# Two transformer layers mixing several attention forms, experts and feed-forward blocks

A Trainium2 kernel in Tile, and a series of changes to it. Each change is traced through the code, then its result is given.

The kernel runs two layers over 512 tokens of width 1024: `phase_a` does latent and forget-gated attention, `phase_b` routes tokens to experts, and `phase_c` does compressed, dilated and stick-breaking attention followed by an up projection. Most weights stream by DMA into `raw` tiles; `split` cuts a tile into a high and a low part, and `mm3` adds three matmuls into PSUM tiles. PSUM has three tags, `acc` with four slots and `s` and `t` with two each, every tile being 128 by 512 fp32. In `phase_c`, `qk_norm` squares a projection, sums the squares with a matmul against `bd`, and forms the inverse root `r` with `Ln` and `Exp`. Tile derives the semaphores from tile accesses, and a tile waits at its first write until its tag has a free slot.

## The inputs

The reference program's inputs, by name, type and shape:

~~~text
x: float32 [1, 512, 1024]
c: float32 [1, 1024]
positions: int32 [1, 512]
w_mod: float32 [1, 1024, 6144]
b_mod: float32 [1, 6144]
g_mix_norm: float32 [1, 1024]
w_in: float32 [1, 1024, 4008]
b_forget: float32 [1, 8]
g_q_lat: float32 [1, 256]
w_q_up: float32 [1, 256, 768]
g_kv_lat: float32 [1, 128]
w_kv_up: float32 [1, 128, 1024]
w_o_mla: float32 [1, 512, 1024]
w_o_fox: float32 [1, 512, 1024]
w_out: float32 [1, 1024, 1024]
g_ffn_norm: float32 [1, 1024]
w_router: float32 [1, 1024, 64]
b_router: float32 [1, 64]
w_exp_gate: float32 [1, 64, 1024, 256]
w_exp_up: float32 [1, 64, 1024, 256]
w_exp_down: float32 [1, 64, 256, 1024]
w_sh_gate: float32 [1, 1024, 256]
w_sh_up: float32 [1, 1024, 256]
w_sh_down: float32 [1, 256, 1024]
g_final: float32 [1024]
norm_mix_2: float32 [1, 1024]
norm_mlp_2: float32 [1, 1024]
w_in_2: float32 [1, 1024, 2956]
qk_gain_nsa_2: float32 [1, 4, 64]
qk_gain_dil_2: float32 [1, 2, 64]
cmp_pe_2: float32 [1, 2, 32, 64]
cmp_w1_2: float32 [1, 2, 2048, 128]
cmp_w2_2: float32 [1, 2, 128, 64]
w_out_2: float32 [1, 768, 1024]
w_up_2: float32 [1, 1024, 4096]
w_down_2: float32 [1, 4096, 1024]
~~~

## The kernel

This version passes the check below. Parts that the changes do not touch are left out, as marked.

~~~python
import math
from contextlib import ExitStack
import numpy as np
import concourse.bass as bass
import concourse.tile as tile
from concourse import mybir
from concourse.bass import ds
from concourse._compat import with_exitstack
F32 = mybir.dt.float32
F32R = mybir.dt.float32r
BF = mybir.dt.bfloat16
I32 = mybir.dt.int32
U32 = mybir.dt.uint32
AF = mybir.ActivationFunctionType
OP = mybir.AluOpType
AX = mybir.AxisListType
T, D, NCH = 512, 1024, 4
KC = D // 128
NEG = -1e30
EPS = 1e-6
def const_table():
    p = np.arange(128)
# ... lines 23 to 44 left out
    def __init__(self, hi, lo):
        self.hi, self.lo = hi, lo
class Kern:
    def __init__(self, ctx, tc, I, out):
        self.ctx, self.tc, self.nc, self.I, self.out = ctx, tc, tc.nc, I, out
        self.keep = ctx.enter_context(tc.tile_pool(name="keep", bufs=1))
        self.wp = ctx.enter_context(tc.tile_pool(name="wp", bufs=1))
        self.ps = ctx.enter_context(tc.tile_pool(name="ps", bufs=1, space=bass.MemoryType.PSUM))
    RAW, HALF = 2048, 1024
    NHI, NLO = 3, 3
    def raw(self, n):
        return self.rp.tile([128, self.RAW], F32, name="raw", bufs=self.nraw)[:, :n]
    def hilo(self, n):
        hi = self.wp.tile([128, self.HALF], F32R, name="whi", bufs=self.NHI)[:, :n]
        lo = self.wp.tile([128, self.HALF], F32R, name="wlo", bufs=self.NLO)[:, :n]
        return hi, lo
    def acc(self, name="acc"):
        return self.ps.tile([128, 512], F32, name=name, tag="acc", bufs=4)
    def sps(self, name="s"):
        return self.ps.tile([128, 512], F32, name=name, tag="s", bufs=2)
    def tps(self, name="t"):
        return self.ps.tile([128, 512], F32, name=name, tag="t", bufs=2)
    def split(self, src, hi, lo):
        self.nc.scalar.activation(hi, src, AF.Copy)
        self.nc.vector.tensor_tensor(lo, src, hi.bitcast(F32), op=OP.subtract)
    def order(self, a, b):
        self.tc.add_manual_dep(b.ins, a.ins.name, mybir.DependencyInfo(
            mybir.DependencyClass.NoSync, mybir.DependencyReason.DATA), reason="order")
    def load_w(self, w, c0, n, k0=0, nk=KC):
        r = self.raw(nk * n).rearrange("p (k n) -> p k n", n=n)
        self.nc.sync.dma_start(r, w.rearrange("(k p) n -> p k n", p=128)[:, k0:k0 + nk, c0:c0 + n])
        return r
    def split_w(self, r):
        _, nk, n = r.shape
        hi, lo = self.hilo(nk * n)
        hi = hi.rearrange("p (k n) -> p k n", n=n)
        lo = lo.rearrange("p (k n) -> p k n", n=n)
        self.split(r, hi, lo)
        return Split(hi, lo)
    def mm3(self, out, lh, ll, rh, rl, start, stop):
        mm = self.nc.tensor.matmul
        mm(out, lh, rh, start=start, stop=False)
        mm(out, lh, rl, start=False, stop=False)
        mm(out, ll, rh, start=False, stop=stop)
    def stream(self, w, c0, n, nk=KC, k0=0):
        r = self.load_w(w, c0, n, k0, nk)
        h = min(nk, self.HALF // n)
        parts = [self.split_w(r[:, j:j + h]) for j in range(0, nk, h)]
        class B:
            def hi(_, k, s):
                return parts[k // h].hi[:, k % h, s]
            def lo(_, k, s):
                return parts[k // h].lo[:, k % h, s]
        return B()
    def proj(self, out, wb, s, act, nk=KC, k0=0, nk_total=None):
        tot = nk_total or nk
        for k in range(nk):
            self.mm3(out, wb.hi(k, s), wb.lo(k, s), act.hi[:, k0 + k, :], act.lo[:, k0 + k, :],
                     start=(k0 + k == 0), stop=(k0 + k == tot - 1))
    def rowcast(self, dst, src_row):
        self.nc.sync.dma_start(dst, src_row.to_broadcast(dst.shape))
    def consts(self):
        nc, keep, I = self.nc, self.keep, self.I
        self.cst = keep.tile([128, 8], F32, name="cst")
        nc.sync.dma_start(self.cst, I["cst"][:, :8])
        with self.tc.tile_pool(name="cs", bufs=1) as tp:
            jp = tp.tile([128, 128], I32, name="jp")
            nc.gpsimd.iota(jp, pattern=[[1, 128]], base=0, channel_multiplier=-1)
            self.ident = keep.tile([128, 128], F32, name="ident")
            nc.vector.tensor_scalar(self.ident, jp[:, :128], 0.0, None, op0=OP.is_equal)
            self.identb = keep.tile([128, 128], BF, name="identb")
            nc.vector.tensor_copy(self.identb, self.ident)
            self.cmask = keep.tile([128, 128], BF, name="cmask")
            nc.vector.tensor_scalar(self.cmask, jp[:, :128], 0.0, NEG, op0=OP.is_gt, op1=OP.mult)
            self.before = keep.tile([128, 128], BF, name="before")
            nc.vector.tensor_scalar(self.before, jp[:, :128], 0.0, None, op0=OP.is_gt)
            self.onesb = keep.tile([128, 128], BF, name="onesb")
            nc.vector.memset(self.onesb, 1.0)
            self.ones = keep.tile([128, 128], F32, name="ones")
            nc.vector.memset(self.ones, 1.0)
        self.eps = keep.tile([128, 1], F32, name="eps")
        nc.vector.memset(self.eps, EPS)
        rows = self.keep.tile([96, 128], F32, name="rows")
# ... lines 128 to 137 left out
        self.cols = keep.tile([128, 96], F32, name="cols")
        nc.vector.tensor_copy(self.cols, pc[:, :96])
        self.cond = keep.tile([128, 8], F32, name="cond")
        self.act_last = nc.scalar.activation(self.cond, self.cols[:, :8], AF.Silu)
    def col(self, name, j):
        return self.cols[:, self.col0[name] + j:self.col0[name] + j + 1]
    def mod_first(self, pool, between):
        nc, I = self.nc, self.I
        condb = pool.tile([128, KC, 32], F32, name="condb", tag="w2k", bufs=4)
        nc.vector.tensor_copy(condb, self.cond[:, :, None].to_broadcast([128, KC, 32]))
        row = pool.tile([1, 2048], F32, name="brow", tag="o3")
# ... lines 149 to 160 left out
        sm = pool.tile([128, 512], F32, name="msm", tag="w2k", bufs=4)
# ... lines 162 to 165 left out
        mc = pool.tile([128, 4, 4], F32, name="mc")
# ... lines 167 to 188 left out
    def rsqrt(self, y, ms, t):
        v = self.nc.vector
        v.tensor_scalar(y.bitcast(I32), ms.bitcast(I32), -0.5, 1597463007.0, op0=OP.mult, op1=OP.add)
        v.tensor_scalar(ms, ms, -0.5, None, op0=OP.mult)
        for _ in range(3):
            v.tensor_tensor(t, y, y, op=OP.mult)
            v.tensor_tensor(t, t, ms, op=OP.mult)
            v.scalar_tensor_tensor(y, t, 1.5, y, op0=OP.add, op1=OP.mult)
    def rstd(self, srcs, st, scr, width=D, after=None):
        nc, n = self.nc, len(srcs)
        for j, src in enumerate(srcs):
            d = nc.scalar.activation(scr(j), src, AF.Square, accum_out=st[:, j:j + 1])
            if after is not None:
                self.order(after, d)
        ms = st[:, 0:n]
        nc.vector.tensor_scalar(ms, ms, 1.0 / width, EPS, op0=OP.mult, op1=OP.add)
        self.rsqrt(st[:, 2 * n:3 * n], ms, st[:, n:2 * n])
        return [st[:, 2 * n + j:2 * n + j + 1] for j in range(n)]
    def softmax_p(self, wk, s_ps, n):
        nc = self.nc
        st = wk.tile([128, 4], F32, name="st", tag="st", bufs=12)
        nc.vector.tensor_reduce(st[:, 1:2], s_ps[:, :n], axis=AX.X, op=OP.max, negate=True)
        P = wk.tile([128, 512], F32, name="P", tag="P", bufs=4)
        nc.scalar.activation(P[:, :n], s_ps[:, :n], AF.Exp, bias=st[:, 1:2], accum_out=st[:, 2:3])
        nc.vector.reciprocal(st[:, 3:4], st[:, 2:3])
        return P, st
    def to_pt(self, P, PT, i):
        nc = self.nc
        t = self.tps()
        for kb in range(i + 1):
            nc.tensor.transpose(t[:, kb * 128:(kb + 1) * 128], P[:, kb * 128:(kb + 1) * 128], self.ident)
        dst = PT[:, :i + 1, i * 128:(i + 1) * 128]
        src = t[:, :(i + 1) * 128].rearrange("p (k q) -> p k q", q=128)
        nc.scalar.activation(dst, src, AF.Copy)
    def causal_pair(self, wk, qs, ks, vs, o):
        nc = self.nc
        PTs = []
        for hs in range(2):
            PT = wk.tile([128, 4, 512], F32, name="PT", tag="PT", bufs=2)
# ... lines 228 to 242 left out
    def rope_pos(self, pool):
        self.pos = pool.tile([128, 512], I32, name="ri", tag="w2k", bufs=4)
        self.rowcast(self.pos, self.I["positions"])
    def rope_tables(self, pool):
        nc, pi = self.nc, self.pos
        tab = pool.tile([128, 4, 512], F32, name="rope", tag="o2")
# ... lines 249 to 257 left out
        for name, off in (("cos", 0.25), ("sin", 0.0)):
            kk = pool.tile([128, 512], F32, name="kk", tag="w2k", bufs=4)
# ... lines 260 to 274 left out
    def phase_a(self):
# ... lines 276 to 278 left out
        self.rp, self.nraw = right.enter_context(tc.tile_pool(name="ar", bufs=1, side="right")), 3
        hp = right.enter_context(tc.tile_pool(name="ah", bufs=1, side="right"))
        hT = Split(hp.tile([128, KC, T], F32R, name="hh", tag="hh"), hp.tile([128, KC, T], F32R, name="hl", tag="hl"))
        att = ExitStack()
        ap = att.enter_context(tc.tile_pool(name="aa", bufs=1, side="right"))
        def unit(name, dt=F32):
            return ap.tile([128, 2, 512], dt, name=name, tag="u4", bufs=12)
        def w2k(name):
            return ap.tile([128, 512], F32, name=name, tag="w2k", bufs=4)
# ... lines 288 to 296 left out
        NL = 424
        wr = w.rearrange("(k p) n -> p k n", p=128)
        lraw, lws = [], {}
        def lat_load(h):
            r = ap.tile([128, 4, NL], F32, name="lraw", tag="PT", bufs=2)
            nc.sync.dma_start(r[:, :, 0:416], wr[:, 4 * h:4 * h + 4, 0:416])
            nc.sync.dma_start(r[:, :, 416:424], wr[:, 4 * h:4 * h + 4, 1952:1960])
            lraw.append(r)
        def lat_w(j):
            if j not in lws:
                lws[j] = self.split_w(lraw[j // 2][:, 2 * (j % 2):2 * (j % 2) + 2])
            return lws[j]
        mc = self.mod_first(ap, lambda: (lat_load(0), lat_w(0), lat_w(1)))
        lat_load(1)
        st = ap.tile([128, 12], F32, name="xst")
# ... lines 312 to 316 left out
        scc = ap.tile([128, KC], F32, name="scc")
# ... lines 318 to 329 left out
        ql = ap.tile([128, 4, T], F32R, name="ql", tag="o0")
        kl = ap.tile([128, 4, T], F32R, name="kl", tag="o1")
# ... lines 332 to 342 left out
            def __getitem__(_, i):
                return lts[i[1] // 2][i[0], i[1] % 2, i[2]]
        lat = Lat()
        ls = ap.tile([128, 24], F32, name="ls")
# ... lines 347 to 352 left out
        bf = ap.tile([128, 8], F32, name="bf")
        self.rowcast(bf, I["b_forget"])
        lf = ap.tile([128, 4, 8], F32, name="lf")
# ... lines 356 to 360 left out
        for j, (o, jo, gn, gj) in enumerate(((qlat, 0, "g_q_lat", 0), (qlat, 1, "g_q_lat", 1), (kvlat, 0, "g_kv_lat", 0))):
# ... lines 362 to 364 left out
            f = ap.tile([128, 512], F32, name="lf_", tag="w2k", bufs=4)
# ... lines 366 to 370 left out
        t12 = ap.tile([64, 512], F32, name="t12", tag="w2k", bufs=4)
        nc.vector.tensor_tensor(t12[0:32], t[:32], cos[0:32], op=OP.mult)
        nc.vector.tensor_tensor(t12[32:64], t[:32], sin[0:32], op=OP.mult)
        sel = ap.tile([64, 96], F32, name="sel")
# ... lines 375 to 380 left out
        fb = ap.tile([128, 4, 512], F32, name="fb", tag="o3")
# ... lines 382 to 386 left out
        def forget():
            z = ap.tile([128, 4, 8], F32, name="z")
            e = ap.tile([128, 4, 8], F32, name="ze")
# ... lines 390 to 401 left out
        jp = ap.tile([128, 512], I32, name="jp", tag="w2k", bufs=4)
# ... lines 403 to 443 left out
        for pr in range(4):
# ... lines 445 to 453 left out
            for u in range(2):
# ... lines 455 to 462 left out
                t2 = ap.tile([96, 512], F32, name="t2", tag="w2k", bufs=4)
# ... lines 464 to 484 left out
        om = Split(ap.tile([128, 4, T], F32R, name="omh", tag="o0"), ap.tile([128, 4, T], F32R, name="oml", tag="o1"))
        of = Split(ap.tile([128, 4, T], F32R, name="ofh", tag="o2"), ap.tile([128, 4, T], F32R, name="ofl", tag="o3"))
        def heads_of(qt, kt, vt, pr, n, o):
            self.causal_pair(ap, [qt[pr][:n, u, :] for u in range(2)], [kt[pr][:n, u, :] for u in range(2)],
                             [lambda kb, j=pr % 2 * 2 + u: vt[pr // 2][:, kb, j * 64:(j + 1) * 64] for u in range(2)],
                             Split(o.hi[:, pr, :], o.lo[:, pr, :]))
        def mla_pair(pr):
            heads_of(q_t, k_t, v_t, pr, 96, om)
# ... lines 493 to 503 left out
        def fox_pair(pr):
            heads_of(fqt, fkt, fvt, pr, 66, of)
        gt = []
        def gates(b):
            t = unit("gt")
            gt.append(t)
            wb = self.stream(w, 1960 + b * 256, 256)
            for j in range(2):
                p = self.acc()
                self.proj(p, wb, slice(j * 128, (j + 1) * 128), hT)
                nc.scalar.activation(t[:, j, :], p, AF.Tanh, scale=0.5)
        mods = []
        for j in range(2, 6):
            acc = []
            def first(q, j=j, acc=acc):
                if not acc:
                    acc.extend(self.mod_steps(j, ap.tile([128, D], F32, name="macc")))
                acc[q]()
            mods += [lambda q=q, f=first: f(q) for q in range(4)]
        def mod_some(n):
            for _ in range(n):
                mods.pop(0)()
# ... lines 526 to 555 left out
        mg = Split(hp.tile([128, KC, T], F32R, name="mgh", tag="hh"), hp.tile([128, KC, T], F32R, name="mgl", tag="hl"))
        for b in range(4):
            wa = self.stream(I["w_o_mla"][0], b * 256, 256, nk=4)
            wf = self.stream(I["w_o_fox"][0], b * 256, 256, nk=4)
            for j in range(2):
# ... lines 561 to 565 left out
                f = ap.tile([128, 512], F32, name="mf", tag="w2k", bufs=4)
                f2 = ap.tile([128, 512], F32, name="mf2", tag="w2k", bufs=4)
# ... lines 568 to 576 left out
        with tc.tile_pool(name="wo", bufs=1, side="right") as wo:
            mgate = wo.tile([128, D], F32, name="mgate")
            for half in range(2):
# ... lines 580 to 595 left out
                for c in range(2):
                    for n in range(2):
                        s = slice(n * 512, (n + 1) * 512)
                        f = wo.tile([128, 512], F32, name="of", bufs=2)
# ... lines 600 to 603 left out
    def open_mid(self):
        self.mid = self.ctx.enter_context(self.tc.tile_pool(name="mid", bufs=1))
        self.xres = self.mid.tile([128, NCH, D], F32, name="xres")
        self.mods = ExitStack()
        mp = self.mods.enter_context(self.tc.tile_pool(name="mods", bufs=1))
        self.gff = mp.tile([128, D], F32, name="gff")
        self.shf = mp.tile([128, D], F32, name="shf")
        self.af = mp.tile([128, D], F32, name="af")
    def ffn_mod(self, pool):
        g = pool.tile([128, D], F32, name="gfn")
        self.rowcast(g, self.I["g_ffn_norm"])
        self.rowcast(self.af, self.modd[2:3, :])
        self.rowcast(self.shf, self.modd[1:2, :])
        self.rowcast(self.gff, self.modd[3:4, :])
        self.nc.vector.scalar_tensor_tensor(self.af, self.af, 1.0, g, op0=OP.add, op1=OP.mult)
    NBR = 9
    AHEAD = 2
# ... lines 621 to 639 left out
    def slot_info(self, cols, ne, base, pay, out):
        nc, ep = self.nc, self.ep
        pi = self.sps("pi")
        for j in range(ne):
            oh = ep.tile([128, NCH, 128], BF, name="oh", bufs=2)
# ... lines 645 to 650 left out
        t = ep.tile([128, 8, 8], F32, name="sli", bufs=2)
        nc.vector.tensor_copy(t[:, :ne, 0:7], v)
        t = t[:, :ne]
        a = ep.tile([128, 8, 3], F32, name="slj", bufs=2)[:, :ne]
# ... lines 655 to 661 left out
    def gather(self, xg, tok):
        return self.nc.gpsimd.indirect_dma_start(
            out=xg, out_offset=None, in_=self.h2d, in_offset=bass.IndirectOffsetOnAxis(ap=tok, axis=0),
            bounds_check=T - 1, oob_is_err=False)
    def expert_in(self, ws, xg):
        nc, ep = self.nc, self.ep
        xT = Split(ep.tile([128, KC, 128], F32R, name="xth", bufs=2), ep.tile([128, KC, 128], F32R, name="xtl", bufs=2))
# ... lines 669 to 681 left out
        hs = ep.tile([128, 256], F32, name="hs", bufs=2)
# ... lines 683 to 685 left out
    def expert_out(self, hs, ws, row, gate):
# ... lines 687 to 690 left out
        hT = ep.tile([128, 2, 128], F32, name="hT", bufs=2)
        nc.vector.tensor_copy(hT, t[:, :256].rearrange("p (j n) -> p j n", j=2))
        y = ep.tile([128, D], F32, name="y", bufs=2)
# ... lines 694 to 704 left out
    def phase_b(self):
        nc, tc, I = self.nc, self.tc, self.I
        xr = self.xres
        E = 64
        bwx = ExitStack()
        self.rp, self.nraw = bwx.enter_context(tc.tile_pool(name="bw", bufs=1)), self.NBR
        loads = {e: self.expert_loads(e) for e in range(self.AHEAD)}
        rt = bwx.enter_context(tc.tile_pool(name="rt", bufs=1))
# ... lines 713 to 715 left out
        hp = hd.enter_context(tc.tile_pool(name="bh", bufs=1, side="right"))
        hT = Split(hp.tile([128, KC, T], F32R, name="h2h"), hp.tile([128, KC, T], F32R, name="h2l"))
        for i in range(NCH):
            st = hp.tile([128, 3], F32, name="st2", bufs=2)
            h2 = hp.tile([128, D], F32, name="h2", tag="h2", bufs=2)
            scr = hp.tile([128, D], F32, name="scr2", tag="scr", bufs=1)
# ... lines 722 to 735 left out
        lg = hp.tile([64, 512], F32, name="lg")
# ... lines 737 to 740 left out
        sco = hp.tile([128, NCH, E], F32, name="sco")
        nc.scalar.activation(sco, pt[:, :256].rearrange("p (c e) -> p c e", c=NCH), AF.Sigmoid)
        br = hp.tile([128, E], F32, name="br")
        self.rowcast(br, I["b_router"])
        cho = hp.tile([128, NCH, E], F32, name="cho")
        nc.vector.tensor_tensor(cho, sco, br[:, None, :].to_broadcast([128, NCH, E]), op=OP.add)
        it = hp.tile([128, 64], I32, name="it")
        nc.gpsimd.iota(it, pattern=[[1, 64]], base=0, channel_multiplier=0)
        i64 = hp.tile([128, 64], F32, name="i64")
        nc.vector.tensor_copy(i64, it)
        g8 = hp.tile([128, NCH, 8, 8], F32, name="g8")
# ... lines 752 to 754 left out
        gs = hp.tile([128, NCH, 8], F32, name="gs")
        nc.vector.tensor_tensor(gs, g8[:, :, :, 0], g8[:, :, :, 1], op=OP.add)
        gm = hp.tile([128, NCH, 8], F32, name="gm")
        gi = hp.tile([128, NCH, 8], U32, name="gi")
        gif = hp.tile([128, NCH, 8], F32, name="gif")
# ... lines 760 to 763 left out
        gk = hp.tile([128, NCH, 8], F32, name="gk")
        g1 = hp.tile([128, NCH, 8], F32, name="g1")
# ... lines 766 to 776 left out
        em = hp.tile([128, NCH, 8], F32, name="em")
        ei = hp.tile([128, NCH, 8], U32, name="ei")
        eif = hp.tile([128, NCH, 8], F32, name="eif")
# ... lines 780 to 783 left out
        M = hp.tile([128, NCH, E], F32, name="M")
        kx = hp.tile([128, NCH, E], F32, name="kx")
        o = hp.tile([128, NCH, E], F32, name="o1", bufs=2)
# ... lines 787 to 789 left out
        for j in range(1, 6):
            o = hp.tile([128, NCH, E], F32, name="o1", bufs=2)
# ... lines 792 to 795 left out
        sm = hp.tile([128, NCH, 2], F32, name="sm")
# ... lines 797 to 800 left out
        Mb = hp.tile([128, NCH, E], BF, name="Mb")
# ... lines 802 to 808 left out
        posm = rt.tile([128, NCH, E], F32, name="posm")
# ... lines 810 to 815 left out
        cnt = rt.tile([1, E + 1], I32, name="cnt")
        nc.vector.tensor_copy(cnt[:, :E], pc[0:1, :E])
        nc.vector.tensor_reduce(cnt[:, E:E + 1], pc[0:1, :E], axis=AX.X, op=OP.max)
        pay = rt.tile([128, NCH, E, 7], BF, name="pay")
        ip = hp.tile([128, 1], I32, name="ip")
        nc.gpsimd.iota(ip, pattern=[[0, 1]], base=0, channel_multiplier=1)
        ipf = hp.tile([128, 1], F32, name="ipf")
# ... lines 823 to 833 left out
        for b in range(4):
            ib_ = hp.tile([128, 128], I32, name="iob", bufs=2)
            nc.gpsimd.iota(ib_, pattern=[[1, 128]], base=128 * b, channel_multiplier=0)
            t = rt.tile([128, 128], BF if b == 0 else F32, name=f"iota{b}")
# ... lines 838 to 840 left out
        hs = Split(hp.tile([128, 2, T], F32R, name="shh"), hp.tile([128, 2, T], F32R, name="shl"))
        sgs = []
        for j in range(2):
            p = self.acc()
            self.proj(p, wg, slice(j * 128, (j + 1) * 128), hT)
            sg = hp.tile([128, 512], F32, name="sg", tag="h2", bufs=2)
# ... lines 847 to 855 left out
        for n in range(2):
            wd = self.stream(I["w_sh_down"][0], n * 512, 512, nk=2)
            s = slice(n * 512, (n + 1) * 512)
            for c in range(NCH):
# ... lines 860 to 863 left out
                f = hp.tile([128, 512], F32, name="shf", tag="scr", bufs=1)
# ... lines 865 to 868 left out
        self.ep = ep = ex.enter_context(tc.tile_pool(name="be", bufs=1, side="right"))
        xgs = []
        for j in range(3):
            t = ep.tile([128, D], F32, name=f"xg{j}")
            nc.vector.memset(t, 0.0)
            xgs.append(t)
        tok = ep.tile([128, E], I32, name="tok")
        row = ep.tile([128, E], I32, name="row")
        gate = ep.tile([128, E], F32, name="gate")
        scat = []
        def info(b):
            s = slice(b * 8, (b + 1) * 8)
            self.slot_info(lambda j: posm[:, :, b * 8 + j], 8, 0, lambda j, c: pay[:, c, b * 8 + j, :],
                           (tok[:, s], row[:, s], gate[:, s]))
        def out(e, hs):
            d = self.expert_out(hs, loads.pop(e), row[:, e:e + 1], gate[:, e:e + 1])
            for o in scat:
                tc.declare_no_dep(d.ins, o.ins, reason="rows of the buffer are unique")
            scat.append(d)
# ... lines 888 to 903 left out
        with tc.If(mx > 128):
            with tc.For_i(0, E) as e:
                c4 = ep.tile([128, NCH], F32, name="c4")
                nc.vector.tensor_copy(c4, posm[:, :, ds(e, 1)].rearrange("p c o -> p (c o)"))
                p4 = ep.tile([128, NCH, 7], BF, name="p4")
                nc.vector.tensor_copy(p4, pay[:, :, ds(e, 1), :].rearrange("p c o f -> p (c o) f"))
                ne = nc.values_load(cnt[0:1, ds(e, 1)], min_val=0, max_val=T)
                for b in range(1, NCH):
                    with tc.If(ne > 128 * b):
                        ws = self.expert_loads(e, dyn=True)
                        o1 = ep.tile([128, 1], I32, name="o_tok")
                        o2 = ep.tile([128, 1], I32, name="o_row")
                        o3 = ep.tile([128, 1], F32, name="o_gate")
# ... lines 917 to 921 left out
        with tc.tile_pool(name="cb", bufs=1) as cp:
            gfin = cp.tile([128, D], F32, name="gfin")
            self.rowcast(gfin, I["g_final"].rearrange("(o d) -> o d", o=1))
            yv = self.yd.rearrange("(t k) d -> t k d", k=6)
            for i in range(NCH):
                yt = cp.tile([128, 6, D], F32, name="yt", bufs=2)
# ... lines 928 to 934 left out
                st = cp.tile([128, 3], F32, name="st3", bufs=2)
# ... lines 936 to 938 left out
    def norm_chunk(self, pool, i, gname, hT, after=None):
        nc = self.nc
        g0 = self.col0[gname]
        x = self.xres[:, i, :]
        xn = pool.tile([128, D], F32, name="xn", tag="xn", bufs=2)
        st = pool.tile([128, 3], F32, name="nst", bufs=2)
        rs = self.rstd([x], st, lambda j: xn, after=after)[0]
        nc.vector.tensor_scalar(xn, x, rs, None, op0=OP.mult)
        for h in range(2):
            t = self.tps()
            for k in range(4):
                kk = 4 * h + k
                nc.tensor.transpose(t[:, k * 128:(k + 1) * 128], xn[:, kk * 128:(kk + 1) * 128], self.ident)
            f = pool.tile([128, 4, 128], F32, name="nf", tag="nf", bufs=2)
            nc.vector.tensor_tensor(f, t.rearrange("p (k n) -> p k n", k=4),
                                    self.cols[:, g0 + 4 * h:g0 + 4 * h + 4, None].to_broadcast([128, 4, 128]),
                                    op=OP.mult)
            sl = (slice(None), slice(4 * h, 4 * h + 4), slice(i * 128, (i + 1) * 128))
            self.split(f, hT.hi[sl], hT.lo[sl])
    def qk_norm(self, pool, p, gcol, dst):
        nc = self.nc
        n = p.shape[-1]
        sq = pool.tile([128, 512], F32, name="qsq", tag="w2k", bufs=3)[:, :n]
        nc.scalar.activation(sq, p, AF.Square)
        tot = self.tps()
        nc.tensor.matmul(tot[:, :n], self.bd, sq, start=True, stop=True)
        r = pool.tile([128, 512], F32, name="qr", tag="w2k", bufs=3)[:, :n]
        nc.scalar.activation(r, tot[:, :n], AF.Ln, bias=self.eps, scale=1.0 / 64)
        nc.scalar.activation(r, r, AF.Exp, scale=-0.5)
        t = pool.tile([128, 512], F32, name="qt", tag="w2k", bufs=3)[:, :n]
        nc.vector.tensor_tensor(t, r, r, op=OP.mult)
        nc.scalar.activation(sq, tot[:, :n], AF.Identity, bias=self.eps, scale=1.0 / 64)
        nc.vector.scalar_tensor_tensor(t, sq, -0.5, t, op0=OP.mult, op1=OP.mult)
        nc.vector.scalar_tensor_tensor(r, t, 1.5, r, op0=OP.add, op1=OP.mult)
# ... lines 973 to 977 left out
    def phase_c(self):
# ... lines 979 to 982 left out
        self.rp, self.nraw = rx.enter_context(tc.tile_pool(name="cr", bufs=1)), 3
        right = ExitStack()
        hp = right.enter_context(tc.tile_pool(name="chp", bufs=1, side="right"))
        hT = Split(hp.tile([128, KC, T], F32R, name="c_hh", tag="hh"), hp.tile([128, KC, T], F32R, name="c_hl", tag="hl"))
        cat = hp.tile([128, 6, T], F32, name="cat")
        w = I["w_in_2"][0]
        pin = nc.scalar.preload_act_table_set("natural_log_exp_and_others")
        self.order(self.act_last, pin)
        with tc.tile_pool(name="cn", bufs=1, side="right") as np_:
            for i in range(NCH):
                self.norm_chunk(np_, i, "norm_mix_2", hT, pin)
        att = ExitStack()
        ap = att.enter_context(tc.tile_pool(name="ca", bufs=1, side="right"))
        cst = I["cst"][:, 8:8 + 22 * 512].rearrange("p (a n) -> p a n", a=22)
        def w2k(name, dt=F32):
            return ap.tile([128, 512], dt, name=name, tag="w2k", bufs=3)
        def unit(name):
            return ap.tile([128, 2, 512], F32, name=name, tag="u4", bufs=6)
        bd = self.bd = ap.tile([128, 128], F32, name="bd")
# ... lines 1002 to 1004 left out
        g = ap.tile([128, 6], F32, name="gains")
# ... lines 1006 to 1008 left out
        gq = ap.tile([128, 2], F32, name="gq")
        nc.vector.tensor_scalar(gq[:, 0:1], g[:, 0:1], 0.125, None, op0=OP.mult)
        nc.vector.tensor_scalar(gq[:, 1:2], g[:, 4:5], 0.125, None, op0=OP.mult)
        gk = ap.tile([128, 1], F32, name="gk")
# ... lines 1013 to 1015 left out
        for j in range(3):
            f = w2k("mkf")
            nc.sync.dma_start(f, cst[:, 13 + j, :])
            m = ap.tile([128, 512], BF, name=f"mk{j}")
            nc.vector.tensor_copy(m, f)
            mk.append(m)
        cm = ap.tile([128, 4, 31], F32, name="cm")
        nc.sync.dma_start(cm, I["cst"][:, 8 + 22 * 512:].rearrange("p (c n) -> p c n", c=4))
        cmb = ap.tile([128, 124], BF, name="cmb")
        nc.vector.tensor_scalar(cmb, cm.rearrange("p c n -> p (c n)"), -1.0, -NEG, op0=OP.add, op1=OP.mult)
        smask = ap.tile([128, 128], BF, name="smask")
        nc.vector.tensor_scalar(smask, self.before, -1.0, -NEG, op0=OP.add, op1=OP.mult)
        ntri = ap.tile([128, 128], F32R, name="ntri")
        nc.vector.tensor_scalar(ntri, self.before, -1.0, None, op0=OP.add)
        nones = ap.tile([128, 128], F32R, name="nones")
        nc.vector.tensor_scalar(nones, self.ones, -1.0, None, op0=OP.mult)
        def aug(t, rows):
            nc.sync.dma_start(t[64:66], rows)
        def nsa_q():
            qa = []
            wb = self.stream(w, 0, 256)
            for j in range(2):
                t = unit("qa")
                aug(t, cst[0:2, 6 + 2 * j:8 + 2 * j, :])
                p = self.acc()
                self.proj(p, wb, slice(j * 128, (j + 1) * 128), hT)
                self.qk_norm(ap, p, [gq[:, 0:1]] * 2, [t[0:64, u, :] for u in range(2)])
                qa.append(t)
            return qa
        def nsa_kv():
            N = 396
            kvt = ap.tile([128, 4, 128], F32, name="kvt")
            kvc, ksw = [ap.tile([128, 512], F32, name=n, tag="PTd", bufs=3).rearrange("p (c n) -> p c n", c=4)
                        for n in ("kvc", "ksw")]
            gt = ap.tile([128, 4, 12], F32, name="gt")
            raws = [self.load_w(w, 256, N, 4 * h, 4) for h in range(2)]
            ps = [self.acc() for _ in range(NCH)]
            for q in range(4):
                wb = self.split_w(raws[q // 2][:, 2 * (q % 2):2 * (q % 2) + 2])
                for k in range(2):
                    kk = 2 * q + k
                    for c in range(NCH):
                        cc = slice(c * 128, (c + 1) * 128)
                        self.mm3(ps[c][:, :N], hT.hi[:, kk, cc], hT.lo[:, kk, cc], wb.hi[:, k], wb.lo[:, k],
                                 kk == 0, kk == KC - 1)
            for c in range(NCH):
                nc.scalar.activation(kvc[:, c], ps[c][:, 0:128], AF.Copy)
                p4 = ps[c][:, 128:384].rearrange("p (s v d) -> p v s d", s=2, v=2)
                nc.vector.tensor_copy(ksw[:, c].rearrange("p (s d) -> p s d", s=2), p4[:, 0])
                nc.scalar.activation(kvt[:, c, 0:128].rearrange("p (s d) -> p s d", s=2), p4[:, 1], AF.Copy)
                nc.vector.tensor_scalar(gt[:, c, :], ps[c][:, 384:396], -80.0, None, op0=OP.max)
            nc.scalar.activation(gt, gt, AF.Exp, scale=-1.0)
            nc.vector.tensor_scalar(gt, gt, 1.0, None, op0=OP.add)
            nc.vector.reciprocal(gt, gt)
            ks = unit("ks")
            for j in range(2):
                nc.sync.dma_start(ks[64:66, j, :], cst[0:2, 10, :])
            t = self.tps()
            for c in range(NCH):
                nc.tensor.transpose(t[:, c * 128:(c + 1) * 128], ksw[:, c], self.ident)
            self.qk_norm(ap, t, [gk, gk], [ks[0:64, u, :] for u in range(2)])
            return kvc, kvt, gt, ks
        def nsa_cmp(kvc):
            w1 = []
            for c in range(2):
                t = ap.tile([128, 16, 128], F32, name="w1", tag="PT", bufs=2)
                nc.sync.dma_start(t, I["cmp_w1_2"][0, c].rearrange("(a p) h -> p a h", p=128))
                w1.append(t)
            misc = ap.tile([128, 512], F32, name="misc", tag="P", bufs=4)
            w2 = misc[:, 0:128].rearrange("p (c d) -> p c d", c=2)
            nc.sync.dma_start(w2, I["cmp_w2_2"][0].rearrange("c h d -> h c d"))
            per = misc[0:32, 128:256]
            nc.sync.dma_start(per, I["cmp_pe_2"][0].rearrange("c (a l) d -> (c a) (l d)", l=2))
            t = self.tps()
            nc.tensor.transpose(t[:, :32], per, self.ident[:32, :32])
            pe = misc[:, 256:288].rearrange("p (c a) -> p c a", c=2)
            nc.vector.tensor_copy(pe, t[:, :32].rearrange("p (c a) -> p c a", c=2))
            t = self.tps()
            for c in range(NCH):
                nc.tensor.transpose(t[:, c * 128:(c + 1) * 128], kvc[:, c], self.ident)
            raws = [ap.tile([128, 512], F32, name="craw", tag="P", bufs=4)[:, :496].rearrange("p (a n) -> p a n", a=16)
                    for _ in range(2)]
# ... lines 1098 to 1107 left out
            for c in range(2):
                for a in range(16):
                    nc.tensor.matmul(ph[:, c * 31:(c + 1) * 31], w1[c][:, a, :], raws[c][:, a, :],
                                     start=(a == 0 and c == 0), stop=(a == 15), skip_group_check=True)
            hid, tg = misc[:, 288:350], misc[:, 352:414]
            nc.vector.tensor_copy(hid, ph[:, :62])
            nc.scalar.activation(tg, ph[:, :62], AF.Square)
            nc.vector.tensor_scalar(tg, tg, 0.044715, 1.0, op0=OP.mult, op1=OP.add)
            nc.vector.tensor_tensor(tg, tg, hid, op=OP.mult)
            nc.vector.tensor_scalar(tg, tg, -50.0, None, op0=OP.max)
            nc.scalar.activation(tg, tg, AF.Exp, scale=-2.0 * math.sqrt(2.0 / math.pi))
            nc.vector.tensor_scalar(tg, tg, 1.0, None, op0=OP.add)
            nc.vector.reciprocal(tg, tg)
            nc.vector.tensor_tensor(hid, hid, tg, op=OP.mult)
            kc = ap.tile([128, 32], F32, name="kc")
            vc = ap.tile([31, 64], F32, name="vc")
            p = self.acc()
            nc.tensor.matmul(p[:64, :31], w2[:, 0, :], hid[:, 0:31], start=True, stop=True)
            kf = misc[:, 416:447]
            nc.vector.memset(kf, 0.0)
            nc.vector.tensor_copy(kf[0:64], p[:64, :31])
# ... lines 1129 to 1134 left out
        def block_proj(c0, b, fin):
            wb = self.stream(w, c0 + 256 * b, 256)
            for j in range(2):
                p = self.acc()
                self.proj(p, wb, slice(j * 128, (j + 1) * 128), hT)
                fin(2 * b + j, p)
        dl = [None] * 6
        def dil_fin(j, p):
            t = dl[j] = unit("dqk")
            if j < 3:
                aug(t, cst[0:2, 2 * j:2 * j + 2, :])
            else:
                for u in range(2):
                    nc.sync.dma_start(t[64:66, u, :], cst[0:2, 10, :])
            gc = gq[:, 1:2] if j < 3 else g[:, 5:6]
            self.qk_norm(ap, p, [gc, gc], [t[0:64, u, :] for u in range(2)])
        sb = [None] * 6
        def sb_fin(j, p):
            t = sb[j] = ap.tile([128, 512], F32, name=f"sqk{j}")
            nc.scalar.activation(t, p, AF.Copy, scale=0.125 if j < 3 else 1.0)
        def v_proj(c0, name):
            vt = ap.tile([128, 4, 384], F32, name=name)
            ps = [self.acc() for _ in range(NCH)]
            for h in range(2):
                wb = self.stream(w, c0, 384, nk=4, k0=4 * h)
                for k in range(4):
                    kk = 4 * h + k
                    for c in range(NCH):
                        cc = slice(c * 128, (c + 1) * 128)
                        self.mm3(ps[c][:, :384], hT.hi[:, kk, cc], hT.lo[:, kk, cc], wb.hi(k, ar), wb.lo(k, ar),
                                 kk == 0, kk == KC - 1)
            for c in range(NCH):
                nc.scalar.activation(vt[:, c, :], ps[c][:, :384], AF.Copy)
            return vt
        def nsa_pair(pr, qt, ks, kvt, gt, kc, vc):
            po = self.acc("po")
            qs = [qt[:66, u, :] for u in range(2)]
            s = self.sps()
            for u in range(2):
# ... lines 1174 to 1180 left out
            P = ap.tile([128, 512], F32, name="Pc", tag="P", bufs=4)
            P3 = P[:, :248].rearrange("p (a n) -> p a n", n=31)
            st = ap.tile([128, 3, 8], F32, name="cst", bufs=2)
            nc.vector.tensor_reduce(st[:, 0], s3, axis=AX.X, op=OP.max)
            nc.vector.tensor_tensor(P3, s3, st[:, 0, :, None].to_broadcast([128, 8, 31]), op=OP.subtract)
            nc.scalar.activation(P3, P3, AF.Exp)
            nc.vector.tensor_tensor(P3.rearrange("p (u c) n -> p u c n", u=2), P3.rearrange("p (u c) n -> p u c n", u=2),
                                    cm[:, None].to_broadcast([128, 2, 4, 31]), op=OP.mult)
            nc.vector.tensor_reduce(st[:, 1], P3, axis=AX.X, op=OP.add)
            nc.vector.tensor_scalar(st[:, 1], st[:, 1], 1e-30, None, op0=OP.max)
            nc.vector.reciprocal(st[:, 2], st[:, 1])
            gv = gt[:, :, 6 * pr:6 * pr + 6].rearrange("p c (u s) -> p u c s", u=2)
            r4 = st[:, 2].rearrange("p (u c) -> p u c", u=2)
            nc.vector.tensor_tensor(r4, r4, gv[:, :, :, 0], op=OP.mult)
            nc.vector.tensor_tensor(P3, P3, st[:, 2, :, None].to_broadcast([128, 8, 31]), op=OP.mult)
            for u in range(2):
# ... lines 1197 to 1200 left out
                pc = ap.tile([31, 512], F32, name="PTc", tag="PTd", bufs=3)
                nc.vector.tensor_copy(pc, t[:31])
                nc.tensor.matmul(po[u * 64:(u + 1) * 64], vc, pc, start=True, stop=False)
            for src in range(2):
                PTs = []
                for u in range(2):
                    PT = ap.tile([128, 4, 512], F32, name="PT", tag="PT", bufs=2)
                    for i in range(NCH):
# ... lines 1209 to 1213 left out
                        gc = (2 * pr + u) * 3 + 1 + src
                        nc.vector.tensor_scalar(P[:, :n], P[:, :n], st[:, 3:4], gt[:, i, gc:gc + 1], op0=OP.mult, op1=OP.mult)
                        self.to_pt(P, PT, i)
                    PTs.append(PT)
# ... lines 1218 to 1222 left out
        def dil_all(vt):
            po = self.acc("po")
            for u in range(2):
                rows = slice(u * 64, (u + 1) * 64)
                for i in range(NCH):
                    n = (i + 1) * 128
                    st = ap.tile([128, 16], F32, name="dst", bufs=2)
                    Ps = []
                    for gr in range(3):
                        k0 = max(0, i - 1) * 128 if gr == 0 else 0
                        s = self.sps()
                        m = n - k0
                        nc.tensor.matmul(s[:, :m], dl[gr][:66, u, i * 128:n], dl[3 + gr][:66, u, k0:n],
                                         start=True, stop=False)
                        nc.tensor.matmul(s[:, :m], self.identb, mk[gr][:, 512 - m:], start=False, stop=True)
                        nc.vector.tensor_reduce(st[:, gr:gr + 1], s[:, :m], axis=AX.X, op=OP.max, negate=True)
                        P = ap.tile([128, 512], F32, name="P", tag="P", bufs=4)
                        nc.scalar.activation(P[:, :m], s[:, :m], AF.Exp, bias=st[:, gr:gr + 1],
                                             accum_out=st[:, 3 + gr:4 + gr])
                        Ps.append((P, k0, m))
                    nc.vector.tensor_reduce(st[:, 6:7], st[:, 0:3], axis=AX.X, op=OP.min)
                    nc.scalar.activation(st[:, 7:10], st[:, 0:3], AF.Exp, scale=-1.0, bias=st[:, 6:7])
                    nc.vector.tensor_tensor(st[:, 10:13], st[:, 7:10], st[:, 3:6], op=OP.mult)
                    nc.vector.tensor_reduce(st[:, 13:14], st[:, 10:13], axis=AX.X, op=OP.add)
                    nc.vector.reciprocal(st[:, 14:15], st[:, 13:14])
                    first = True
                    for gr in range(3):
# ... lines 1250 to 1255 left out
                        PT = ap.tile([128, 4, 128], F32, name="PTd", tag="PTd", bufs=3)
# ... lines 1257 to 1264 left out
        def sb_pair(pr, vt):
# ... lines 1266 to 1268 left out
            A = [self.sps("sbA") for _ in range(2)]
            B = [self.tps("sbB") for _ in range(2)]
            C = [self.acc("sbC") for _ in range(2)]
            def at(u, kb):
                return ((A[u], 0), (B[u], 0), (C[u], 0), (B[u], 384))[kb]
            def score(u, kb, start):
                t, c0 = at(u, kb)
                n = 512 - kb * 128
                rows = slice(u * 64, (u + 1) * 64)
                mm(t[:, c0:c0 + n], tk[rows, kb * 128:(kb + 1) * 128], tq[rows, kb * 128:], start=start, stop=False,
                   skip_group_check=True)
                mm(t[:, c0:c0 + 128], self.identb, smask, start=False, stop=True, skip_group_check=True)
            for u in range(2):
                score(u, 1, True)
                score(u, 3, False)
                score(u, 2, True)
                score(u, 0, True)
            sp = {}
            pt = [ap.tile([128, 4, 512], F32R, name="sp", tag="PT", bufs=2) for _ in range(2)]
            pc = ap.tile([128, 2, 512], F32R, name="spc")
            for u in range(2):
                for kb, t, n in ((1, B[u], 512), (2, C[u], 256), (0, A[u], 512)):
                    t = t[:, :n]
                    e = ap.tile([128, 512], F32, name="sbe", tag="P", bufs=4)[:, :n]
                    nc.scalar.activation(e, t, AF.Abs)
                    nc.scalar.activation(e, e, AF.Exp, scale=-1.0)
                    nc.scalar.activation(e, e, AF.Ln, bias=1.0)
                    nc.vector.scalar_tensor_tensor(e, t, 0.0, e, op0=OP.max, op1=OP.add)
                    c2 = slice(256 * u, 256 * u + 256)
                    h = Split(pc[:, 0, c2], pc[:, 1, c2]) if kb == 2 else Split(pt[u][:, 2 * kb], pt[u][:, 2 * kb + 1])
                    self.split(e, h.hi, h.lo)
                    sp[u, kb] = h
            def part(u, kb, j):
                h = sp[u, 1 if kb == 3 else kb]
                c0 = at(u, kb)[1]
                return (h.hi, h.lo)[j][:, c0:c0 + 512 - kb * 128]
            def after(u, kb):
                t, c0 = at(u, kb)
                for k2 in range(kb + 1, NCH):
                    o = c0 + (k2 - kb) * 128
                    for j in range(2):
                        mm(t[:, o:o + 512 - k2 * 128], nones, part(u, k2, j), start=False, stop=False,
                           skip_group_check=True)
            def tri(t, h):
                for j, x in enumerate((h.hi, h.lo)):
                    mm(t, ntri, x, start=False, stop=(j == 1), skip_group_check=True)
            def weights(t):
                n = t.shape[-1]
                a = ap.tile([128, 512], F32, name="sba", tag="PTd", bufs=3)[:, :n]
                nc.scalar.activation(a, t, AF.Exp)
                return a
            def out(a, u, kb, start, stop):
                c0 = at(u, kb)[1]
                mm(po[u * 64:(u + 1) * 64, kb * 128:], vt[:, kb, (2 * pr + u) * 64:(2 * pr + u + 1) * 64],
                   a[:, c0:c0 + 512 - kb * 128], start=start, stop=stop, skip_group_check=True)
# ... lines 1324 to 1337 left out
            nc.scalar.activation(cat[:, 3 + pr, :], po, AF.Copy)
        kvc, kvt, gt, ks = nsa_kv()
        qa = nsa_q()
        kc, vc = nsa_cmp(kvc)
        block_proj(1804, 0, sb_fin)
        block_proj(1804, 1, sb_fin)
        nsa_pair(0, qa[0], ks, kvt, gt, kc, vc)
        sv = v_proj(2572, "sv")
        sb_pair(0, sv)
        block_proj(1804, 2, sb_fin)
        nsa_pair(1, qa[1], ks, kvt, gt, kc, vc)
        block_proj(652, 0, dil_fin)
        block_proj(652, 1, dil_fin)
# ... lines 1351 to 1355 left out
        att.close()
        def out_half(pool, name, act, nkk, half, fin, k0=0):
            ps = [self.acc() for _ in range(4)]
            for kk in range(nkk):
                if kk % 2 == 0:
                    r = self.load_w(I[name][0], 0, D, k0 + kk, 2)
                wb = self.split_w(r[:, kk % 2:kk % 2 + 1])
                for c in range(2):
                    cc = slice((2 * half + c) * 128, (2 * half + c + 1) * 128)
                    for n in range(2):
                        s = slice(n * 512, (n + 1) * 512)
                        self.mm3(ps[2 * c + n], act.hi[:, kk, cc], act.lo[:, kk, cc], wb.hi[:, 0, s], wb.lo[:, 0, s],
                                 kk == 0, kk == nkk - 1)
            for c in range(2):
                i = 2 * half + c
                for n in range(2):
                    s = slice(n * 512, (n + 1) * 512)
                    nc.vector.tensor_tensor(xr[:, i, s], xr[:, i, s], ps[2 * c + n], op=OP.add)
                fin(i)
        mT = Split(hp.tile([128, KC, T], F32R, name="m_hh", tag="hh"), hp.tile([128, KC, T], F32R, name="m_hl", tag="hl"))
        nr = ExitStack()
        np_ = nr.enter_context(tc.tile_pool(name="mn", bufs=1, side="right"))
        co = Split(np_.tile([128, 6, T], F32R, name="cath"), np_.tile([128, 6, T], F32R, name="catl"))
# ... lines 1379 to 1384 left out
        up = uh.enter_context(tc.tile_pool(name="mu", bufs=1, side="right"))
        for half in range(2):
            u = Split(up.tile([128, 16, T], F32R, name="uh", bufs=1), up.tile([128, 16, T], F32R, name="ul", bufs=1))
            for b in range(8):
                wb = self.stream(I["w_up_2"][0], half * 2048 + b * 256, 256)
                for j in range(2):
                    p = self.acc()
                    self.proj(p, wb, slice(j * 128, (j + 1) * 128), mT)
                    f = up.tile([128, 512], F32, name="mr", bufs=2)
# ... lines 1394 to 1414 left out
    def store_x(self):
        for i in range(NCH):
            self.nc.sync.dma_start(self.out[0, i * 128:(i + 1) * 128, :], self.xres[:, i, :])
@with_exitstack
def block_kernel(ctx, tc, I, out, phases="A"):
    K = Kern(ctx, tc, I, out)
# ... lines 1421 to 1423 left out
    else:
# ... lines 1425 to 1429 left out
        if "B" in phases:
            with tc.tile_pool(name="xx", bufs=1) as xp:
                K.rp, K.nraw = xp, 2
                K.modd = tc.dram_tile([4, D], F32, name="modd")
                for j in range(2, 6):
                    for f in K.mod_steps(j, xp.tile([128, D], F32, name="macc")):
# ... lines 1436 to 1445 left out
_INS = ['x', 'c', 'positions', 'w_mod', 'b_mod', 'g_mix_norm', 'w_in', 'b_forget', 'g_q_lat', 'w_q_up', 'g_kv_lat',
# ... lines 1447 to 1449 left out
def kernel(**inputs):
# ... lines 1451 to 1455 left out
    for name in _INS + ['cst']:
        a = _np.ascontiguousarray(inputs[name]) if name != 'cst' else const_table()
        arrays[f"in_{name}_dram"] = a
        I[name] = nc.dram_tensor(f"in_{name}_dram", a.shape, mybir.dt.from_np(a.dtype), kind="ExternalInput").ap()
    out = nc.dram_tensor("out_0_dram", (1, T, D), F32, kind="ExternalOutput").ap()
# ... lines 1461 to 1465 left out
~~~

## The check

Each version is built for the chip and then run in the instruction-level simulator with its race detector on. The run must end, and the outputs must be finite and agree with the reference within bounds. A version can fail by a data race (a PSUM bank conflict among them), a semaphore race, a deadlock, NaN or inf, wrong values, a read of memory that it has not written, or a refusal by the build. The simulator fills memory that was never written with NaN and refuses most reads of bytes that still belong to an earlier tile. Tile gives a tile its slot at its first write; tiles of one tag take their slots in the order in which the code first writes them, while other ready work may be reordered; a deadlock over slots is found when the kernel is built.

## Change 1, to the kernel above

~~~diff
--- before.py
+++ after.py
@@ -965,11 +965,6 @@
         r = pool.tile([128, 512], F32, name="qr", tag="w2k", bufs=3)[:, :n]
         nc.scalar.activation(r, tot[:, :n], AF.Ln, bias=self.eps, scale=1.0 / 64)
         nc.scalar.activation(r, r, AF.Exp, scale=-0.5)
-        t = pool.tile([128, 512], F32, name="qt", tag="w2k", bufs=3)[:, :n]
-        nc.vector.tensor_tensor(t, r, r, op=OP.mult)
-        nc.scalar.activation(sq, tot[:, :n], AF.Identity, bias=self.eps, scale=1.0 / 64)
-        nc.vector.scalar_tensor_tensor(t, sq, -0.5, t, op0=OP.mult, op1=OP.mult)
-        nc.vector.scalar_tensor_tensor(r, t, 1.5, r, op0=OP.add, op1=OP.mult)
         for u in range(2):
             if dst[u] is None:
                 continue
@@ -1045,8 +1040,8 @@
         def nsa_kv():
             N = 396
             kvt = ap.tile([128, 4, 128], F32, name="kvt")
-            kvc, ksw = [ap.tile([128, 512], F32, name=n, tag="PTd", bufs=3).rearrange("p (c n) -> p c n", c=4)
-                        for n in ("kvc", "ksw")]
+            kvc = w2k("kvc").rearrange("p (c n) -> p c n", c=4)
+            ksw = w2k("ksw").rearrange("p (c n) -> p c n", c=4)
             gt = ap.tile([128, 4, 12], F32, name="gt")
             raws = [self.load_w(w, 256, N, 4 * h, 4) for h in range(2)]
             ps = [self.acc() for _ in range(NCH)]
@@ -1081,7 +1076,7 @@
                 t = ap.tile([128, 16, 128], F32, name="w1", tag="PT", bufs=2)
                 nc.sync.dma_start(t, I["cmp_w1_2"][0, c].rearrange("(a p) h -> p a h", p=128))
                 w1.append(t)
-            misc = ap.tile([128, 512], F32, name="misc", tag="P", bufs=4)
+            misc = ap.tile([128, 512], F32, name="misc", tag="w2k", bufs=3)
             w2 = misc[:, 0:128].rearrange("p (c d) -> p c d", c=2)
             nc.sync.dma_start(w2, I["cmp_w2_2"][0].rearrange("c h d -> h c d"))
             per = misc[0:32, 128:256]
~~~

The change drops the refinement step that follows `Ln` and `Exp` in `qk_norm`, and moves `kvc`, `ksw` and `misc` from the tags `PTd` and `P` to `w2k`. Two things are to be checked: whether the three `w2k` slots can serve `kvc`, `ksw`, `misc` and each call's `sq` and `r` in first-write order, and whether the unrefined `r` keeps the outputs within bounds.

In first-write order `w2k` serves the three `mkf` tiles, each read by its copy into `m`, then `kvc`, `ksw`, and the `sq` and `r` of the call in `nsa_kv`. `kvc`, `ksw` and `sq` fill three slots. `sq` squares `t`, which the four transposes of `ksw` wrote, so `ksw` is past its last read and its slot goes to `r`. In `nsa_q` each call asks for two slots beside `kvc`. `misc` follows and takes a slot that an `sq` or `r` of these calls has left. The transposes of `kvc` in `nsa_cmp` need no further `w2k` tile, so `kvc` leaves. After that, `misc` and one call's pair make three.

`r` is `Exp` of -0.5 times `Ln` of `tot` / 64 + `eps`, which is already the inverse root. The dropped lines were one Newton step on it, correcting table error only. The `Exp` tables are off by at most 187 ULP over [-10, 10], about 2.2e-5. `dil_all` and `sb_pair` use `Exp` and `Ln` results uncorrected, so `r` now has about the precision that the attention weights already have. Two normalised vectors of length 8 and the factor 0.125 in `gq` give a product of at most 8, so two such errors move it by about 3.5e-4 at most before the gains.

Verdict: it passes the check.

Result: the version passed the check.

## Change 2, on top of change 1

~~~diff
--- before.py
+++ after.py
@@ -965,6 +965,11 @@
         r = pool.tile([128, 512], F32, name="qr", tag="w2k", bufs=3)[:, :n]
         nc.scalar.activation(r, tot[:, :n], AF.Ln, bias=self.eps, scale=1.0 / 64)
         nc.scalar.activation(r, r, AF.Exp, scale=-0.5)
+        t = pool.tile([128, 512], F32, name="qt", tag="w2k", bufs=3)[:, :n]
+        nc.vector.tensor_tensor(t, r, r, op=OP.mult)
+        nc.scalar.activation(sq, tot[:, :n], AF.Identity, bias=self.eps, scale=1.0 / 64)
+        nc.vector.scalar_tensor_tensor(t, sq, -0.5, t, op0=OP.mult, op1=OP.mult)
+        nc.vector.scalar_tensor_tensor(r, t, 1.5, r, op0=OP.add, op1=OP.mult)
         for u in range(2):
             if dst[u] is None:
                 continue
~~~

The change puts the refinement step back into `qk_norm`, with its third `w2k` tile `t`, while `kvc`, `ksw` and `misc` stay in that tag. Two things are to be checked: whether `sq`, `r` and `t` can each get one of the three `w2k` slots while `kvc` or `misc` is still to be read, and whether `sq` is rewritten only after the `tot` matmul has read it.

The `w2k` order is `kvc`, `ksw`, then `sq`, `r` and `t` of the call in `nsa_kv`. The four transposes read `ksw` before `Square` runs, so `ksw` returns its slot. `kvc`, `sq` and `r` then hold all three, and `nc.vector.tensor_tensor(t, r, r, op=OP.mult)`, the first write of `t`, finds none. `sq` is still read by the line that multiplies it into `t`, and `r` by the line that adds 1.5 to `t`; both need `t` written.

`kvc` leaves only after its transposes in `nsa_cmp`. They write a `tps` tile, which in its tag comes behind the `tot` tiles of the two `nsa_q` calls. Each `tot` is first written by a matmul that reads that call's `sq`, and that `sq` stands behind `t` in `w2k`. So `t` waits for `kvc`, `kvc` for the later `tps` tile, that tile for `tot`, `tot` for the next `sq`, and that `sq` for `t`.

The rewrite of `sq` reads `tot`, which the matmul writes after reading `sq`, so that order holds. It frees no `w2k` slot, and the circle stays closed.

Verdict: it deadlocks.

Result: the version deadlocked.

~~~text
DeadlockException: Deadlock detected!
Tile qt_11203 (needed by I-11204, InstTensorTensor from kernel.py::969) is waiting for a slot of tag 'w2k' of pool 'ca' (bufs=3); all of that tag's slots are held by kvc_11046, qr_11200, qsq_11196.
Tile whi_11462 (needed by I-11464, InstActivation from kernel.py::68) is waiting for a slot of tag 'whi' (without tag= or offset=, a tile's tag is its name) of pool 'wp' (bufs=3); all of that tag's slots are held by whi_11394, whi_11398, whi_11458.
Tile raw_12046 (needed by I-12047, InstDMACopy from kernel.py::75) is waiting for a slot of tag 'raw' (without tag= or offset=, a tile's tag is its name) of pool 'cr' (bufs=3); all of that tag's slots are held by raw_11456, raw_11801, raw_11859.
[cut]
~~~

## Change 3, to the kernel above

~~~diff
--- before.py
+++ after.py
@@ -965,11 +965,6 @@
         r = pool.tile([128, 512], F32, name="qr", tag="w2k", bufs=3)[:, :n]
         nc.scalar.activation(r, tot[:, :n], AF.Ln, bias=self.eps, scale=1.0 / 64)
         nc.scalar.activation(r, r, AF.Exp, scale=-0.5)
-        t = pool.tile([128, 512], F32, name="qt", tag="w2k", bufs=3)[:, :n]
-        nc.vector.tensor_tensor(t, r, r, op=OP.mult)
-        nc.scalar.activation(sq, tot[:, :n], AF.Identity, bias=self.eps, scale=1.0 / 64)
-        nc.vector.scalar_tensor_tensor(t, sq, -0.5, t, op0=OP.mult, op1=OP.mult)
-        nc.vector.scalar_tensor_tensor(r, t, 1.5, r, op0=OP.add, op1=OP.mult)
         for u in range(2):
             if dst[u] is None:
                 continue
~~~

The change removes the refinement step from `qk_norm`, along with its tile `t`, so that `r` comes from `Ln` and `Exp` alone. Two things are to be checked: whether `r` without the refinement is accurate enough to keep the outputs within bounds, and whether the remaining `w2k` tiles `sq` and `r` are written before every read and get their slots in first-write order.

`r` is written by `Ln` with `scale=1.0 / 64` and `bias=self.eps`, then by `Exp` with `scale=-0.5`: the inverse root of the mean square by formula. For a relative error d in it, the removed Newton step left about 1.5·d², so it removed table error and nothing else. The Trainium skill, page "ScalarE: Activation LUTs", gives 187 ULP for `Exp` over [-10, 10], about 2.2e-5. Before the gains, two normalised vectors have length 8 each, and the 0.125 in `gq` makes their product at most 8. Two such errors move it by 8 × 4.4e-5, about 3.5e-4, so a weight moves by less than 0.1 percent. `Ln`, for which the page gives no figure, already serves `sb_pair` uncorrected. The formula is unchanged, and the outputs stay within bounds.

`Square` writes `sq` over all `n` columns before the matmul with `start=True` reads it into `tot`; `Ln` writes the same `n` columns of `r` before `Exp` reads them. In `w2k` the `mkf` tiles end with their copies into `m`, while `kvc` and `ksw` lie in `PTd` and `misc` in `P`. A call takes two of three slots, in the order `sq`, `r`, and the third can already serve the next call's `sq`.

Verdict: it passes the check.

Result: the version passed the check.

## Change 4, on top of change 1

~~~diff
--- before.py
+++ after.py
@@ -1276,7 +1276,7 @@
             for u in range(2):
                 score(u, 1, True)
                 score(u, 3, False)
-                score(u, 2, True)
+                score(u, 2, u == 0)
                 score(u, 0, True)
             sp = {}
             pt = [ap.tile([128, 4, 512], F32R, name="sp", tag="PT", bufs=2) for _ in range(2)]
~~~

The change makes the first score matmul into `C[u]` in `sb_pair` pass `start=True` only for `u` equal to 0. Two things are to be checked: whether the written-bits of the columns that `C[1]` uses are clear when `score(1, 2, ...)` first writes them, and whether `C[0]` and `C[1]` lie in banks such that one start flag serves both groups.

`v_proj` runs just before `sb_pair` and takes all four `acc` slots for `ps`. Its `mm3` calls write columns 0 to 383 of each on all 128 partitions, which sets their written-bits; the copies into `vt` only read them, and ScalarE changes no bits. `C[0]` and `C[1]` carry the tag `acc`, so `C[1]` gets a slot that a `ps` tile wrote. `score(1, 2, ...)` has `n` = 512 - 256 = 256 and `c0` = 0, so its first matmul goes to columns 0 to 255, all with bits set, and now has `start` false. By the Trainium skill, page "PSUM — Partial Sum Buffer", such a matmul adds to what is there.

Each `acc` tile is 512 fp32, 2048 bytes, one whole bank. A start flag clears the bits of its own bank only, so the start into `C[0]` leaves those of `C[1]` set. `score(u, 3, False)` differs: it shares the bank `B[u]` with `score(u, 1, True)`.

The first matmul into `C[1]` thus reads a sum of `v_proj`, bytes of an earlier tile, which the simulator refuses. A chip would add the old projection to the scores.

Verdict: it reads memory that it has not written, or goes out of bounds.

Result: the version read memory that it had not written, or went out of bounds.

~~~text
RuntimeError: Attempt to read data for psum tensor sbC_11907 (id: 755) accessed memory that's potentially conflicting with
  - acc_11778 (line 62, id: 746)
~~~
